# A change to a kernel

A Trainium2 kernel in raw Bass. Each change is traced through the code before it is run; then its result is given, and at the end why.

## The inputs

From the reference program:

~~~python
D_MODEL = 1024
BATCH = 1
SEQ = 512
DEPTH = 1
GRID_W = 64
CTX_LEN = 256
EPS = 1e-6
MLA_HEADS = 8
MLA_NOPE = 64
MLA_ROPE = 32
MLA_V_HEAD = 64
MLA_Q_LORA = 384
MLA_KV_LORA = 256
MLA_WIDTH = MLA_HEADS * MLA_V_HEAD
MLA_SCALE = (MLA_NOPE + MLA_ROPE) ** -0.5
ROPE_AXIS_DIM = MLA_ROPE // 2
ROPE_THETA = 10000.0
Q_BLOCK = 128
GLA_HEADS = 4
GLA_HEAD_K = 128
GLA_HEAD_V = 128
GLA_KEY = GLA_HEADS * GLA_HEAD_K
GLA_VALUE = GLA_HEADS * GLA_HEAD_V
GLA_QSCALE = GLA_HEAD_K ** -0.5
GATE_RANK = 16
GATE_NORM = 16.0
GLA_CHUNK = 64
D_FF = 2816
CONV_W = 3
IN_SPLITS = (MLA_Q_LORA, MLA_KV_LORA, MLA_ROPE, GLA_KEY, GLA_KEY, GLA_VALUE, GLA_VALUE, 2 * GATE_RANK, 2 * D_MODEL)
IN_COLS = sum(IN_SPLITS)
DEPTH_2 = 4
N_MIXERS = 3
N_A = (DEPTH_2 + 2) // 3
N_B = (DEPTH_2 + 1) // 3
N_C = DEPTH_2 // 3
D_RNN = 1280
A_HEADS = 16
A_HEAD_DIM = D_RNN // A_HEADS
A_CONV = 4
LRU_C = 8.0
D_SGU = D_MODEL
SGU_CHUNK = 128
SGU_GROUPS = 8
SGU_GROUP_DIM = D_SGU // SGU_GROUPS
C_CONV = 3
def setup_inputs(seed=0):
    out = dict(first_inputs(seed))
    for name, value in second_inputs(seed + 1).items():
        if name != "x":
            out[name + "_2"] = value
    return out
def setup_inputs(seed=0):
    import zlib
    import numpy as np
    out = dict(_drawn_inputs(seed))
    spreads = {}
    factors = {'b_ada': 2.752,
     'norm1_g': 3.047,
     'q_norm_g': 8.0,
     'kv_norm_g': 7.597,
     'gla_b_decay': 6.361,
     'gla_norm_g': 6.332,
     'conv_b': 39.556,
     'a_gate_a_b_2': 3.757,
     'norm2_g': 7.045}
    for name, (base, spread) in spreads.items():
        noise = np.random.default_rng([zlib.crc32(name.encode()), seed]).standard_normal(out[name].shape)
        drawn = base * np.exp(spread * noise) if base else spread * noise
        out[name] = jnp.asarray(drawn.astype(out[name].dtype))
    for name, factor in factors.items():
        out[name] = (out[name] * factor).astype(out[name].dtype)
    return out
~~~

## The kernel

This version passes the check below. Parts that the changes do not touch are left out, as marked.

~~~python
from contextlib import ExitStack
import numpy as np
import concourse.bass as bass
from concourse import mybir
F32 = mybir.dt.float32
F32R = mybir.dt.float32r
ALU = mybir.AluOpType
ACT = mybir.ActivationFunctionType
AX = mybir.AxisListType
P = 128
D = 1024
KT = D // P
# ... lines 13 to 18 left out
SLOTS = 4
BANKS = 4
TP = 8
LAYERS = 4
RT = 1280 // P
# ... lines 24 to 68 left out
    at, n = {part: OUT_AHEAD + i for i, part in enumerate(AHEAD)}, OUT_KVNORM + 2
    for name, i, count in gla_order():
        at[name, i] = n
# ... lines 72 to 99 left out
GROUP = 4
def unit_of(u):
    group, head, part = u // GROUP, u // 2 % 2, u % 2
# ... lines 103 to 105 left out
OUT_MERGE = OUT_ATT + 2 * UNITS
OUT_MIX = OUT_MERGE + 4 * KT
# ... lines 108 to 123 left out
def build(nc, io, names, upto=None, start_x=False):
    n_panels = io["weights"].shape[0]
    with ExitStack() as whole:
        def sem(name):
            return whole.enter_context(nc.semaphore(name))
        def sb(name, shape, dt=F32):
            return whole.enter_context(nc.sbuf_tensor(name, shape, dt))
        x = sb("x", [P, KT, T])
        h_hi = sb("h_hi", [P, KT, T], F32R)
        h_lo = sb("h_lo", [P, KT, T], F32R)
        w_raw = sb("w_raw", [P, SLOTS, TP * P])
        w_hi = sb("w_hi", [P, SLOTS, TP * P], F32R)
        w_lo = sb("w_lo", [P, SLOTS, TP * P], F32R)
        table = sb("table", [P, names["width"]])
        ones = sb("ones", [P, P])
# ... lines 139 to 141 left out
        square_sum, root, rstd = (norms[:, 2 + i, :] for i in range(3))
# ... lines 143 to 145 left out
        def col(name, i=0):
            return table[:, names[name] + i:names[name] + i + 1]
# ... lines 148 to 162 left out
        M = memory
        acc = whole.enter_context(nc.psum_tensor("acc", [P, BANKS, T], F32))
        stat = whole.enter_context(nc.psum_tensor("stat", [P, T], F32))
        side = whole.enter_context(nc.psum_tensor("side", [P, 3, T], F32))
        raw_in = [sem(f"raw_in{s}") for s in range(SLOTS)]
        hi_made = sem("hi_made")
        panel_made = sem("panel_made")
        panel_used = sem("panel_used")
        out_made = sem("out_made")
        out_taken = [sem(f"out_taken{b}") for b in range(BANKS)]
        const_in = sem("const_in")
        x_in = sem("x_in")
        squared = sem("squared")
        h_hi_made = sem("h_hi_made")
        summed = sem("summed")
# ... lines 178 to 183 stand in the diff
        rec_cl_exp = sem("rec_cl_exp")
        rec_cl_ln = sem("rec_cl_ln")
        rec_cl_made = sem("rec_cl_made")
        rec_tap = sem("rec_tap")
        rec_conv = sem("rec_conv")
        rec_hi_made = sem("rec_hi_made")
# ... lines 190 to 235 left out
        PE_NORMS = 0 if start_x else 2
# ... lines 237 to 243 left out
        def wait_made(eng, o, turn=None):
            eng.wait_ge(out_made, turn.value(o + 1) if turn else o + 1)
        def wait_taken(eng, o, turn=None):
# ... lines 247 to 256 left out
        with ExitStack() as first:
            def fb(name, shape, dt=F32):
                return first.enter_context(nc.sbuf_tensor(name, shape, dt))
# ... lines 260 to 271 left out
            with nc.sbuf_tensor("ada", [P, ADA_SLOTS, D], F32) as ada:
# ... lines 273 to 275 left out
            with ExitStack() as part:
                def fa(name, shape, dt=F32):
                    return part.enter_context(nc.sbuf_tensor(name, shape, dt))
                with ExitStack() as norm_part:
                    xc = norm_part.enter_context(nc.sbuf_tensor("xc", [P, KT, C], F32))
                    with nc.sbuf_tensor("ada_n", [P, 2, D], F32) as ada_n:
                        pass
                    norm_part.enter_context(nc.sbuf_tensor("ada_n_room", [P, 2, D], F32))
                    cvec = norm_part.enter_context(nc.sbuf_tensor("cvec", [P, D], F32))
                    norm_part.enter_context(nc.sbuf_tensor("mod_room", [P, D], F32))
                    mod_rows = norm_part.enter_context(nc.sbuf_tensor("mod_rows", [P, D], F32))
                    ada_more = norm_part.enter_context(nc.sbuf_tensor("ada_more", [P, ADA_FIRST - 2 - ADA_SLOTS, D], F32))
                with nc.sbuf_tensor("low_square", [P, QL * T + KVL * TC], F32) as low_square:
# ... lines 289 to 303 left out
                with nc.sbuf_tensor("zq_tail", [P, T], F32R) as zq_tail:
                    pass
                decay_w = fa("decay_w", [P, GH * P])
                with nc.sbuf_tensor("rope_q", [P, 2, T], F32) as rope_q:
# ... lines 308 to 313 left out
            with ExitStack() as part:
                om_hi = fa("om_hi", [P, 4, T], F32R)
                om_lo = fa("om_lo", [P, 4, T], F32R)
                with ExitStack() as att:
                    def ft(name, shape, dt=F32):
                        return att.enter_context(nc.sbuf_tensor(name, shape, dt))
# ... lines 320 to 322 left out
                    with nc.sbuf_tensor("kv_hi", [P, KVL, TC], F32R) as kv_hi:
# ... lines 324 to 434 left out
        def first_block_sp(sp, load_panel):
# ... lines 436 to 453 left out
            for n in range(SLOTS, 2 * SLOTS):
                sp.wait_ge(panel_made, n - SLOTS + 1)
                load_panel(sp, n % SLOTS, n)
            for i, m in enumerate(range(ADA_FIRST, 6 * KT)):
                load_ada(m)
                if i % 4 == 3:
# ... lines 460 to 466 stand in the diff
                for k in range(n):
                    slot, cols = next_tile()
                    if ready:
                        ready(k)
                    (ah, al), (bh, bl) = parts_a[k], parts_b[k]
                    mm(a[:, 0:wa], w_hi[:, slot, cols], ah, k == 0, False)
                    mm(a[:, 0:wa], w_hi[:, slot, cols], al, False, False)
                    mm(b[:, 0:wb], w_hi[:, slot, cols], bh, k == 0, False)
                    mm(b[:, 0:wb], w_hi[:, slot, cols], bl, False, False)
                    ia = mm(a[:, 0:wa], w_lo[:, slot, cols], ah, False, k == n - 1)
                    if k == n - 1:
                        ia.then_inc(out_made, 1)
                    ib = mm(b[:, 0:wb], w_lo[:, slot, cols], bh, False, k == n - 1)
                ib.then_inc(out_made, 1)
            h_parts = [(h_hi[:, k, :], h_lo[:, k, :]) for k in range(KT)]
# ... lines 482 to 490 left out
            def first_two():
                a, b = begin_out(), begin_out()
                pe.wait_ge(panel_made, 1)
                for k in range(KT + SECOND_LAG):
                    if k < KT:
                        cols = slice(P * k, P * k + P)
                        pe.wait_ge(h_lo_made, k + 1)
# ... lines 498 to 500 left out
                        if k == KT - 1:
                            ins.then_inc(out_made, 1)
                    j = k - SECOND_LAG
                    if j == 0:
                        pe.wait_ge(panel_made, 2)
                    if j >= 0:
                        cols = slice(P * j, P * j + P)
                        ins = mm(b, w_hi[:, 1, cols], h_hi[:, j, :], j == 0, False)
                        if j == KT - 1:
                            ins.then_inc(panel_used, 1)
                        mm(b, w_hi[:, 1, cols], h_lo[:, j, :], False, False)
                        ins = mm(b, w_lo[:, 1, cols], h_hi[:, j, :], False, j == KT - 1)
                ins.then_inc(out_made, 1)
                tile[0] += 2 * TP
            pe.wait_ge(silu_made, 1)
            for j in range(KT):
                ada_block(j)
                if j == 1:
                    pe.wait_ge(summed, KT)
                    pe.matmul(stat[:, :], ones[:, :], square_sum[:, :], start=True, stop=True).then_inc(first_stat, 1)
# ... lines 521 to 526 left out
            pe.wait_ge(root_made, 1)
            for k in range(KT):
                pe.wait_ge(squared, KT + k + 1)
                pe.matmul(stat[:, 0:C], ones[:, :], ctx_squares[:, k, :], start=(k == 0), stop=(k == KT - 1)).then_inc(summed, 1)
            for _ in range(QL - 2 + len(AHEAD)):
                project(h_parts)
            pe.wait_ge(h_lo_made, 2 * KT)
# ... lines 534 to 537 left out
            for k in range(KT):
# ... lines 539 to 542 left out
                for tb in range(KB):
# ... lines 544 to 548 left out
                    if k == KT - 1 and tb < 4:
                        ins.then_inc(out_made, 1)
# ... lines 551 to 553 left out
            def token_sums(tiles, n, at):
# ... lines 555 to 559 left out
                ins.then_inc(out_made, 1)
# ... lines 561 to 563 left out
            def gla_part(name, i):
# ... lines 565 to 569 left out
                if name == "gate":
# ... lines 571 to 575 left out
                    for c0, c1 in ((0, T), (T, TC)):
                        out = begin_out()
                        pe.matmul(out[:, 0:c1 - c0], decay_w[rows, P * h:P * h + P], glow[rows, c0:c1], start=True,
                                  stop=True).then_inc(out_made, 1)
                if name == "turned":
# ... lines 581 to 583 left out
                    for b0, b1 in ((0, 4), (4, KB)):
# ... lines 585 to 587 left out
                        ins.then_inc(out_made, 1)
# ... lines 589 to 612 left out
                if name == "sum":
# ... lines 614 to 617 left out
                    ins.then_inc(out_made, 1)
                if name == "spread":
                    pe.wait_ge(head_diag, i + 1)
                    out = begin_out()
                    pe.matmul(out[:, :], ones[:, :], square[:, i % 2, :], start=True, stop=True).then_inc(out_made, 1)
                if name == "keys":
                    pe.wait_ge(key_diag, 1)
                    for c0, c1 in ((0, T), (T, TC)):
                        out = begin_out()
                        pe.matmul(out[:, 0:c1 - c0], ones[:, :], key_spread[:, c0:c1], start=True, stop=True)\
                          .then_inc(out_made, 1)
# ... lines 629 to 664 left out
            for tb in range(KB):
# ... lines 666 to 672 left out
                ins.then_inc(out_made, 1)
            def scores(u):
                assert turn.out == out_scores(u)
                h, qb = unit_of(u)
                for c0, c1 in ((0, T), (T, TC)):
                    out = begin_out()
                    pe.matmul(out[:, 0:c1 - c0], q_t[0:QK, h, P * qb:P * qb + P], k_t[0:QK, h, c0:c1],
                              start=True, stop=True).then_inc(out_made, 1)
# ... lines 681 to 711 left out
            for u in range(UNITS):
# ... lines 713 to 716 left out
                if u == UNITS - 1:
                    project(h_parts)
                turn_probs(u)
            project(h_parts)
            values(UNITS // GROUP - 1, range(KB))
            assert turn.out == OUT_MERGE + 2
            for m in range(KT):
                if m:
                    project(h_parts)
                    project(h_parts)
                project([(om_hi[:, k, :], om_lo[:, k, :]) for k in range(4)],
                        (lambda k: pe.wait_ge(om_lo_made, k + 1)) if m == 0 else None)
                project([(og_hi[:, k, :], og_lo[:, k, :]) for k in range(4)],
                        (lambda k: pe.wait_ge(og_lo_made, k + 1)) if m == 0 else None)
# ... lines 731 to 741 stand in the diff
                    project([(ff_hi[:, group % 2, k, :], ff_lo[:, group % 2, k, :]) for k in range(n)],
                            (lambda k: pe.wait_ge(ff_lo_made, FF1_GROUPS[group][k] + 1)) if m == 0 else None)
            up(0)
            up(1)
            down(0)
            up(2)
            down(1)
            down(2)
            assert turn.out == FIRST_OUTS and tile[0] % TP == 0
        def first_block_act(act, feed):
# ... lines 752 to 767 left out
            def sq(k, norm, src):
                if norm != 1 and KT * norm + k >= 2:
                    act.wait_ge(summed, KT * norm + k - 1)
                w = sums(norm)
                act.activation(squares(norm, k), src[:, k, 0:w], ACT.Square).then_inc(squared, 1)
            def root_of(norm):
                if norm == 0:
                    act.wait_ge(first_stat, 1)
                elif norm == 1:
                    act.wait_ge(summed, 2 * KT)
                else:
                    act.wait_ge(stat_made, norm + 1 - PE_NORMS)
                if norm:
                    act.wait_ge(rstd_made, norm)
                w = sums(norm)
                act.activation(root[:, 0:w], stat[:, 0:w], ACT.Sqrt, bias=col("eps"), scale=1.0 / D).then_inc(root_made, 1)
# ... lines 784 to 792 left out
            act.wait_ge(rstd_made, 1)
            for k in range(KT):
                act.wait_ge(n_scaled_made, k + 1)
                act.activation(h_hi[:, k, :], x[:, k, :], ACT.Copy).then_inc(h_hi_made, 1)
# ... lines 797 to 802 left out
            def take_root(o, out, n, count):
                wait_made(act, o)
                act.activation(out, bank(o)[:, 0:P * n:P], ACT.Sqrt, bias=col("eps"), scale=1.0 / count).then_inc(out_taken[o % BANKS], 1)
# ... lines 806 to 833 left out
            act.wait_ge(h_lo_made, 2 * KT)
# ... lines 835 to 851 left out
            def gate_logs(u):
# ... lines 853 to 861 left out
                act.activation(ln[:, :], ln[:, :], ACT.Ln, bias=col("one")).then_inc(gla_ln, 1)
# ... lines 863 to 865 left out
            def sum_decays(u):
# ... lines 867 to 875 left out
                act.activation(ke[:, :], b_cum[:, 0:T], ACT.Exp, scale=-1.0 / GATE_NORM).then_inc(gla_e, 1)
            def head_square(h):
# ... lines 878 to 880 left out
                act.activation(square[:, h % 2, :], side[:, h % 2, :], ACT.Square).then_inc(gla_sq, 1)
# ... lines 882 to 903 left out
            for u in range(GLA_STEPS):
# ... lines 905 to 923 left out
                if u == GLA_STEPS - 3:
                    for k in range(QL):
                        act.activation(zq_hi[k], z_q[:, k, :], ACT.Copy, scale=col("q_norm", k)).then_inc(lr_hi, 1)
# ... lines 927 to 956 left out
            def exps(u):
# ... lines 958 to 961 left out
                for i, (c0, c1) in enumerate(((0, T), (T, TC))):
                    act.activation(prob[:, u % 2, c0:c1], bank(o + i)[:, 0:c1 - c0], ACT.Exp, scale=score_scale[:, 0, qb:qb + 1],
                                   bias=att_stat[:, u % 2, 1:2], accum_out=att_stat[:, u % 2, 2 + i:3 + i])\
                       .then_inc(out_taken[(o + i) % BANKS], 1)
            def pair_high(pair):
                act.wait_ge(att_o, pair + 1)
                act.activation(om_hi[:, pair, :], side[:, pair % 2, :], ACT.Copy).then_inc(om_hi_made, 1)
            exps(0)
            for u in range(UNITS):
# ... lines 971 to 977 left out
                act.activation(low_blocks[:, :, cols], side[:, 2, :].rearrange("p (b q) -> p b q", b=4), ACT.Copy)
                act.activation(high_blocks[:, :, cols], stat[:, 0:2 * P].rearrange("p (b q) -> p b q", b=2),
# ... lines 980 to 983 left out
            act.activation(rec_cl[:, 0, :], table[:, names["a_lambda"]:names["a_lambda"] + 2 * RT],
                           ACT.Exp, scale=-1.0).then_inc(rec_cl_exp, 1)
            act.wait_ge(rec_cl_exp, 1)
            act.activation(rec_cl[:, 1, :], rec_cl[:, 0, :], ACT.Ln, bias=col("one")).then_inc(rec_cl_ln, 1)
# ... lines 988 to 990 left out
                    act.wait_ge(mg_lo_made, m - 1)
                take(o, gate_m[:, m % 2, :], func=ACT.Sigmoid)
                take(o + 1, gate_g[:, m % 2, :], func=ACT.Sigmoid)
                act.wait_ge(mg_made, m + 1)
                act.activation(mg_hi[:, m, :], gate_m[:, m % 2, :], ACT.Copy).then_inc(mg_hi_made, 1)
# ... lines 996 to 1002 stand in the diff
            def high(group, i):
                j = FF1_GROUPS[group][i]
                wait_taken(act, out_ff_up(group) + 2 * i + 1)
                act.activation(ff_hi[:, group % 2, i, :], spare_bank[j % 2], ACT.Copy).then_inc(ff_hi_made, 1)
            def up(group):
# ... lines 1008 to 1016 left out
            for k in range(KT):
                wait_taken(act, o + k)
                act.wait_ge(summed, KT * NORM0 + k - 1)
                act.activation(spare_bank[k % 2], x[:, k, :], ACT.Square, scale=col("final1", k)).then_inc(squared, 1)
                if k:
                    act.wait_ge(own_summed, k)
                act.activation(side[:, 0, :], x[:, k, :], ACT.Square).then_inc(own_squared, 1)
# ... lines 1024 to 1026 left out
                act.activation(h_hi[:, k, :], x[:, k, :], ACT.Copy, scale=gain2[:, KT + k:KT + k + 1]).then_inc(h_hi_made, 1)
        last_of = [slice(CHUNK - 1, CHUNK), slice(0, 1)]
        def first_block_dve(dve, feed, feed_low):
# ... lines 1030 to 1037 left out
            def own(ins, s, count):
                ins.then_inc(s, 1)
                dve.wait_ge(s, count)
            def add_up(k, norm):
                w = sums(norm)
                dve.wait_ge(squared, KT * norm + k + 1)
                if k == 0:
                    if norm > PE_NORMS:
                        dve.wait_ge(stat_made, norm - PE_NORMS)
                    dve.tensor_copy(square_sum[:, 0:w], squares(norm, k)).then_inc(summed, 1)
                else:
                    dve.wait_ge(summed, KT * norm + k)
                    dve.tensor_tensor(square_sum[:, 0:w], squares(norm, k), square_sum[:, 0:w], ALU.add)\
                       .then_inc(summed, 1)
            def rstd_of(norm):
                w = sums(norm)
                dve.wait_ge(root_made, norm + 1)
                own(dve.reciprocal(rstd[:, 0:w] if norm < PE_NORMS else side[:, 0, :], root[:, 0:w]), rstd_made, norm + 1)
            def normed(norm, src, k):
                own(dve.tensor_tensor(src[:, k, :], src[:, k, :], rstd[:, 0:sums(norm)], ALU.mult), normed_made, KT * norm + k + 1)
            def modulated(n0, src, hi, lo, s):
                for k in range(KT + 1):
# ... lines 1060 to 1062 left out
                    if k:
                        dve.wait_ge(h_hi_made, n0 + k)
                        dve.tensor_tensor(lo[:, k - 1, :], src[:, k - 1, :], hi[:, k - 1, :].bitcast(F32),
                                          ALU.subtract).then_inc(h_lo_made, 1)
# ... lines 1067 to 1094 left out
            dve.wait_ge(h_lo_made, 2 * KT)
# ... lines 1096 to 1119 left out
            dve.tensor_copy(v_tok[:, 4, :], side[:, 1, :]).then_inc(side_taken, 1)
            dve.tensor_copy(v_tok[:, 5, :], side[:, 2, :]).then_inc(side_taken, 1)
# ... lines 1122 to 1290 left out
            for m in range(KT):
# ... lines 1292 to 1298 left out
                own(dve.tensor_tensor(gm, gm, gg, ALU.add), mg_made, m + 1)
                dve.wait_ge(mg_hi_made, m + 1)
                own(dve.tensor_tensor(mg_lo[:, m, :], gm, mg_hi[:, m, :].bitcast(F32), ALU.subtract), mg_lo_made, m + 1)
            dve.wait_ge(rec_cl_ln, 1)
            for i, scale in ((0, -16.0), (2, 8.0), (3, -8.0)):
                dve.tensor_scalar(rec_cl[:, i, :], rec_cl[:, 1, :], scale, None, ALU.mult).then_inc(rec_cl_made, 1)
            dve.wait_ge(x_in, 32 + 16 * KT)
            def gated_add(o, k, gate):
# ... lines 1307 to 1318 stand in the diff
                        dve.wait_ge(h_lo_made, 2 * KT + k - 1)
                    dve.scalar_tensor_tensor(out=spare_bank[k % 2], in0=x[:, k, :], scalar=gain2[:, k:k + 1], in1=side[:, 0, :],
                                             op0=ALU.mult, op1=ALU.mult).then_inc(n_scaled_made, 1)
                if k:
                    dve.wait_ge(h_hi_made, 2 * KT + k)
                    dve.scalar_tensor_tensor(out=h_lo[:, k - 1, :], in0=spare_bank[(k - 1) % 2], scalar=mod[:, 3 * KT + k - 1, 0:1],
                                             in1=h_hi[:, k - 1, :].bitcast(F32), op0=ALU.add, op1=ALU.subtract).then_inc(h_lo_made, 1)
            def grid(ap):
                return ap.rearrange("p (r c) -> p r c", r=GRID_H)
            def convolved(o, j):
                src, conv = grid(bank(o)), grid(ff_conv[:, j % 2, :])
                wait_made(dve, o)
                link(dve.tensor_scalar(conv, src, col("conv_w", FF1 * 4 + j), col("conv_b", j), ALU.mult, ALU.add))
# ... lines 1332 to 1361 left out
            def both_sums(k):
                scaled_sum, own_sum, own_square = square_sum[:, :], square[:, 0, :], side[:, 0, :]
                dve.wait_ge(squared, KT * NORM0 + k + 1)
                if k == 0:
                    dve.wait_ge(stat_made, NORM0 - PE_NORMS)
# ... lines 1367 to 1377 left out
                dve.scalar_tensor_tensor(out=h_lo[:, k, :], in0=x[:, k, :], scalar=gain2[:, KT + k:KT + k + 1],
                                         in1=h_hi[:, k, :].bitcast(F32), op0=ALU.mult, op1=ALU.subtract).then_inc(h_lo_made, 1)
# ... lines 1380 to 1395 left out
        def _(sp):
            sp.dma_start(table[:, :], io["table"]).then_inc(const_in, 16)
            sp.dma_start(ones[:, :], io["ones"]).then_inc(const_in, 16)
# ... lines 1399 to 1409 left out
            with sp.Fori(0, turns) as it:
                for slot in range(SLOTS):
                    sp.wait_ge(panel_made, it * SLOTS + (lead - SLOTS + slot + 1))
                    load_panel(sp, slot, it * SLOTS + (lead + slot))
            for n in range(lead + SLOTS * turns, n_panels):
                sp.wait_ge(panel_made, n - SLOTS + 1)
# ... lines 1416 to 1421 left out
        def _(pool):
            half = TP * P // 2
            def high(slot):
                pool.tensor_scalar(w_hi[:, slot, 0:half], w_raw[:, slot, 0:half], 1.0, 1.0, ALU.mult, ALU.mult)
                pool.tensor_scalar(w_hi[:, slot, half:], w_raw[:, slot, half:], 1.0, 1.0, ALU.mult, ALU.mult).then_inc(hi_made, 1)
            def low_then_high(slot, made, landed, used):
# ... lines 1428 to 1430 left out
                if used is not None:
                    pool.wait_ge(panel_used, used)
                pool.wait_ge(hi_made, made)
                pool.tensor_tensor(w_lo[:, slot, 0:half], w_raw[:, slot, 0:half], w_hi[:, slot, 0:half].bitcast(F32), ALU.subtract)
                pool.tensor_tensor(w_lo[:, slot, half:], w_raw[:, slot, half:], w_hi[:, slot, half:].bitcast(F32),
                                   ALU.subtract).then_inc(panel_made, 1)
# ... lines 1437 to 1451 left out
        def _(pe):
# ... lines 1453 to 1456 left out
            def next_tile():
                t = tile[0]
                tile[0] += 1
                slot = t // TP % SLOTS
                if t % TP == 0:
                    pe.wait_ge(panel_made, turn.value(t // TP + 1))
                    pending[0] = t >= TP
                return slot, slice(P * (t % TP), P * (t % TP) + P)
            def mm(out, lhs, rhs, start, stop, group=False):
                ins = pe.matmul(out, lhs, rhs, start=start, stop=stop, skip_group_check=group)
                if pending[0]:
                    ins.then_inc(panel_used, 1)
                    pending[0] = False
                return ins
            def skip_to_panel():
                while tile[0] % TP:
                    tile[0] += 1
            def begin_out():
                o = turn.out
                turn.out += 1
                if o >= BANKS:
                    v = o // BANKS
                    pe.wait_ge(out_taken[o % BANKS], turn.value(v, turn.rate // BANKS))
                return bank(o)
            def project(parts, ready=None):
                out = begin_out()
                for k, (hi, lo) in enumerate(parts):
                    slot, cols = next_tile()
                    if ready:
                        ready(k)
                    last = k == len(parts) - 1
                    mm(out, w_hi[:, slot, cols], hi, k == 0, False)
                    mm(out, w_hi[:, slot, cols], lo, False, False)
                    ins = mm(out, w_lo[:, slot, cols], hi, False, last)
                ins.then_inc(out_made, 1)
            h_parts = [(h_hi[:, k, :], h_lo[:, k, :]) for k in range(KT)]
            def down_in_two(parts, ready):
                outs = []
                for ks in (range(0, HALF), range(HALF, len(parts))):
                    for i in range(BANKS):
                        if ks[0] == 0:
                            outs.append(begin_out())
                        out = outs[i]
                        for k in ks:
                            slot, cols = next_tile()
# ... lines 1502 to 1505 left out
                            mm(out, w_hi[:, slot, cols], hi, k == 0, False)
                            mm(out, w_hi[:, slot, cols], lo, False, False)
                            ins = mm(out, w_lo[:, slot, cols], hi, False, last)
                        if last:
                            ins.then_inc(out_made, 1)
                for _ in range(BANKS, KT):
                    project(parts)
            def norm_sum(norm):
                pe.wait_ge(summed, KT * (norm + 1))
# ... lines 1515 to 1520 stand in the diff
                for half in range(2):
                    for m in range(HALF):
                        project(h_parts, ready_h(norm) if half == 0 and m == 0 else None)
                        if half == 0 and m == 0:
                            norm_sum(norm)
                            if inst == 0:
                                pe.wait_ge(own_summed, KT)
                                pe.matmul(side[:, 0, :], ones[:, :], square[:, 0, :], start=True, stop=True).then_inc(own_stat, 1)
                    for m in range(HALF * half, HALF * half + HALF):
                        for gate in range(2):
                            project([(M["rec_hi"][:, k, :], M["rec_lo"][:, k, :]) for k in BD[m]],
                                    lambda i, m=m: wait_taken(pe, rec_x_out(inst, BD[m][i])))
                    skip_to_panel()
                for m in range(RT):
                    project(h_parts)
                down_in_two([(M["rec_hi"][:, k, :], M["rec_lo"][:, k, :]) for k in range(RT)],
                            lambda k: wait_taken(pe, rec_y_out(inst, k)))
            def spatial(norm):
                for half in range(2):
                    outs = [begin_out() for _ in range(4)]
                    for k in range(KT):
# ... lines 1542 to 1544 left out
                        if half == 0:
                            pe.wait_ge(h_lo_made, KT * norm + k + 1 - H_SKIP)
# ... lines 1547 to 1549 left out
                        for tb in range(4):
# ... lines 1551 to 1554 left out
                            if k == KT - 1:
                                ins.then_inc(out_made, 1)
                    if half == 0:
                        pe.wait_ge(rstd_made, norm + 1)
# ... lines 1559 to 1563 left out
                for kind, g in SPATIAL_ORDER:
# ... lines 1565 to 1573 left out
                    ins.then_inc(out_made, 1)
# ... lines 1575 to 1585 left out
            def looped(parts):
                assert tile[0] % TP == 0
                with pe.Fori(0, 2) as it:
                    turn.it, turn.rate = it, SLOTS
                    for _ in range(SLOTS):
                        project(parts)
                turn.it = None
                turn.out += SLOTS
                tile[0] += SLOTS * TP
            def mlp(layer, norm):
                for j in range(8):
                    project(h_parts, ready_h(norm) if j == 0 else None)
                    if j == 0:
                        norm_sum(norm)
                for group in range(1, UG + 1):
                    if group < UG:
                        looped(h_parts)
                    pe.wait_ge(hid_lo_made, FF2 * layer + 8 * group)
                    half = (group - 1) % 2
# ... lines 1605 to 1611 stand in the diff
                (lambda n: recurrent(layer // 3, n), spatial, short_conv)[layer % 3](norm)
# ... lines 1613 to 1619 stand in the diff
                x_ready(k)
                if KT * norm + k >= 2:
                    act.wait_ge(summed, KT * norm + k - 1)
                act.activation(squares(norm, k), x[:, k, :], ACT.Square).then_inc(squared, 1)
                if gain is not None:
                    if k == 0 and h_free:
                        wait_made(act, h_free - 1)
                    act.activation(h_hi[:, k, :], x[:, k, :], ACT.Copy, scale=col(*gain_at(gain, k))).then_inc(h_hi_made, 1)
            def norm_root(norm):
                act.wait_ge(stat_made, norm + 1 - PE_NORMS)
                if norm:
                    act.wait_ge(rstd_made, norm)
                act.activation(root[:, :], stat[:, :], ACT.Sqrt, bias=col("eps_eps" if norm == NORM0 else "eps"), scale=1.0 / D)\
                   .then_inc(root_made, 1)
            def recurrent(inst, layer, norm):
# ... lines 1635 to 1641 left out
                def gates(o, m):
                    wait_made(act, o)
                    act.activation(M["rec_a"][:, m, :], bank(o), ACT.Sigmoid,
                                   bias=col("a_gate_a_b", RT * inst + m)).then_inc(out_taken[o % BANKS], 1)
                    wait_made(act, o + 1)
                    act.activation(bank(o + 1), bank(o + 1), ACT.Sigmoid,
                                   bias=col("a_gate_x_b", RT * inst + m)).then_inc(rec_ig, 1)
                def decays(done, gate_o):
                    for i in range(HALF + 1):
                        if i < HALF:
# ... lines 1652 to 1656 left out
                            act.activation(M["rec_u"][:, i, :], a, ACT.Tanh, scale=rec_cl[:, 2, m:m + 1]).then_inc(rec_tanh, 1)
                            act.activation(decay_square()[i], a, ACT.Exp, scale=rec_cl[:, 0, m:m + 1]).then_inc(rec_tanh, 1)
                        if i:
# ... lines 1660 to 1662 left out
                            act.activation(a, a, ACT.Exp, scale=rec_cl[:, 3, m:m + 1]).then_inc(rec_decay, 1)
                def roots(done, part):
                    for i in part:
                        act.wait_ge(rec_ratio, done + i + 1)
                        act.activation(s_at[i], M["rec_u"][:, i, :], ACT.Sqrt).then_inc(rec_sqrt, 1)
# ... lines 1668 to 1674 left out
                if inst == 0:
                    act.wait_ge(own_stat, 1)
                    act.activation(square[:, 1, :], side[:, 0, :], ACT.Sqrt, bias=col("eps"), scale=1.0 / D).then_inc(own_root, 1)
# ... lines 1678 to 1708 left out
            def spatial(layer, norm):
# ... lines 1710 to 1714 left out
                for half in range(2):
                    for tb in range(4):
                        wait_made(act, o)
                        act.activation(M["sgu_v"][:, tb, 512 * half:512 * half + 512], bank(o), ACT.Gelu_apprx_tanh,
                                       scale=M["sgu_stat"][:, 0, tb:tb + 1]).then_inc(out_taken[o % BANKS], 1)
# ... lines 1720 to 1727 left out
                act.activation(M["sgu_stat"][:, 2, :], M["sgu_stat"][:, 1, :], ACT.Sqrt, bias=col("eps"),
                               scale=1.0 / D).then_inc(sgu_root, 1)
# ... lines 1730 to 1762 left out
            def gain_at(gain, k):
                name, layer = gain
                return name, KT * layer + k
            if start_x:
                act.wait_ge(const_in, CONSTS)
                for k in range(KT):
                    feed(k, NORM0, ("norm_mix", 0), lambda k: act.wait_ge(x_in, 16 * KT), None)
            else:
                first_block_act(act, feed)
            norm = NORM0
            for layer in range(LAYERS)[:upto]:
                (lambda l, n: recurrent(l // 3, l, n), spatial, short_conv)[layer % 3](layer, norm)
                o = mix_down(layer)
                for k in range(KT):
                    feed(k, norm + 1, ("norm_mlp", layer), lambda k: wait_taken(act, o + k), o)
                mlp(layer, norm + 1)
                norm += 2
                o = mlp_down(layer)
# ... lines 1781 to 1787 stand in the diff
                dve.wait_ge(squared, KT * norm + k + 1)
                if k == 0:
                    if norm > PE_NORMS:
                        dve.wait_ge(stat_made, norm - PE_NORMS)
                    dve.tensor_copy(square_sum[:, :], squares(norm, k)).then_inc(summed, 1)
                else:
                    dve.wait_ge(summed, KT * norm + k)
                    dve.tensor_tensor(square_sum[:, :], squares(norm, k), square_sum[:, :], ALU.add).then_inc(summed, 1)
                return h
            def feed_low(k, norm, gain):
                name, layer = gain
                dve.wait_ge(h_hi_made, KT * norm + k + 1 - H_SKIP)
                dve.scalar_tensor_tensor(out=h_lo[:, k, :], in0=x[:, k, :], scalar=col(name, KT * layer + k),
                                         in1=h_hi[:, k, :].bitcast(F32), op0=ALU.mult, op1=ALU.subtract).then_inc(h_lo_made, 1)
            def norm_rstd(norm):
                dve.wait_ge(root_made, norm + 1)
                dve.reciprocal(rstd[:, :], root[:, :]).then_inc(rstd_made, 1)
                dve.wait_ge(rstd_made, norm + 1)
            def add_to_x(o, k, turn=None):
                wait_made(dve, o, turn)
                tile = x[:, k, :] if turn is None else x[:, bass.ds(turn.it * SLOTS + k, 1), :].rearrange("p a t -> p (a t)")
                dve.tensor_tensor(tile, bank(o), tile, ALU.add).then_inc(out_taken[o % BANKS], 1)
# ... lines 1810 to 1813 left out
            def recurrent(inst, layer, norm):
# ... lines 1815 to 1818 left out
                def scaled_bank(o, made_sem):
                    wait_made(dve, o)
                    dve.tensor_tensor(bank(o), bank(o), rstd[:, :], ALU.mult).then_inc(made_sem, 1)
                def convolved(o, m):
# ... lines 1823 to 1826 left out
                    for back in range(A_TAPS):
                        tap = w[A_TAPS - 1 - back]
                        dve.wait_ge(rec_tap, n0 + back + 1)
                        if back == 0:
                            dve.tensor_scalar(acc_, xr, tap, col("a_conv_b", first + m), ALU.mult, ALU.add).then_inc(rec_tap, 1)
# ... lines 1832 to 1862 left out
                def first_norm(i):
                    if i == 0:
                        dve.wait_ge(own_root, 1)
                        dve.reciprocal(square[:, 1, :], square[:, 1, :]).then_inc(own_rstd, 1)
# ... lines 1867 to 1934 left out
            def spatial(layer, norm):
# ... lines 1936 to 1942 left out
                dve.tensor_copy(M["sgu_stat"][:, 0, :], side[:, 0, 0:4]).then_inc(sgu_col_taken, 1)
                o += 8
                dve.wait_ge(sgu_root, 1)
                dve.reciprocal(M["sgu_stat"][:, 3, :], M["sgu_stat"][:, 2, :]).then_inc(sgu_norm, 1)
# ... lines 1947 to 1950 left out
                for kind, g in SPATIAL_ORDER:
                    if kind == "u":
                        wait_made(dve, o)
                        dve.tensor_tensor(M["sgu_u"][:, g, :], bank(o), rstd[:, :], ALU.mult).then_inc(out_taken[o % BANKS], 1)
# ... lines 1955 to 1973 left out
            def short_conv(layer, norm):
# ... lines 1975 to 1978 left out
                for m in range(KT):
# ... lines 1980 to 1984 left out
                    dve.tensor_tensor(g, bank(o), rstd[:, :], ALU.mult).then_inc(out_taken[o % BANKS], 1)
                    taken(o)
                    wait_made(dve, o + 1)
                    dve.tensor_tensor(xv, bank(o + 1), rstd[:, :], ALU.mult).then_inc(out_taken[(o + 1) % BANKS], 1)
# ... lines 1989 to 1999 left out
                    dve.tensor_tensor(b, bank(o + 2), rstd[:, :], ALU.mult).then_inc(out_taken[(o + 2) % BANKS], 1)
# ... lines 2001 to 2021 left out
            def mlp(layer, norm):
# ... lines 2023 to 2028 left out
                for group in range(1, UG + 1):
                    if group < UG:
# ... lines 2031 to 2035 left out
                        dve.wait_ge(hid_lo_made, FF2 * layer + 8 * (group + 1))
                        with dve.Fori(0, 2) as it:
                            turn.it = it
                            for k in range(SLOTS):
                                add_to_x(o + k, k, turn)
                        o += 8
# ... lines 2042 to 2054 stand in the diff
                for k in range(KT):
                    feed(k, NORM0)
                    feed_low(k, NORM0, ("norm_mix", 0))
            else:
                first_block_dve(dve, feed, feed_low)
            norm = NORM0
            for layer in range(LAYERS)[:upto]:
                o = (lambda l, n: recurrent(l // 3, l, n), spatial, short_conv)[layer % 3](layer, norm)
                assert o == mix_down(layer)
                add_and_feed(o, norm + 1, ("norm_mlp", layer))
                o = mlp(layer, norm + 1)
                assert o == mlp_down(layer)
# ... lines 2067 to 2075 stand in the diff
def packed(tiles):
    n = len(tiles)
    pad = -n % TP
    if pad:
        tiles = np.concatenate([tiles, np.zeros((pad, P, P), tiles.dtype)])
    return tiles.reshape(-1, TP, P, P).transpose(0, 2, 1, 3)
def moving(w, k0, kt, c0, cols):
    part = w[P * k0:P * (k0 + kt), c0:c0 + cols]
    return part.reshape(kt, P, cols // P, P).transpose(0, 2, 1, 3).reshape(-1, P, P)
def block_diagonal(gate_w, m, k):
    tile = np.zeros((P, P), gate_w.dtype)
# ... lines 2087 to 2135 left out
    return np.asarray(a).reshape(-1, P).T
def second_table(g):
    return {
        "norm_mix": features(g["norm_mix_g_2"]), "norm_mlp": features(g["norm_mlp_g_2"]),
        "last_g": features(g["final_norm_g_2"]), "a_conv_w": features(g["a_conv_w_2"]),
        "a_conv_b": features(g["a_conv_b_2"]), "a_gate_a_b": features(g["a_gate_a_b_2"]),
# ... lines 2142 to 2147 stand in the diff
    s = np.arange(P)
    return {
        "ones": np.ones((P, P), np.float32),
        "sgu_mask": (s[:, None] <= s[None, :]).astype(np.float32),
        "sgu_w": w_s.transpose(2, 0, 1), "sgu_bias": np.broadcast_to(bias[None], (P, SG, P)),
    }
def input_columns(w_in):
    sizes = {"q": 384, "kv": 256, "rope": ROPE, "gq": 512, "gk": 512, "gv": 512, "gr": 512, "glow": 32, "gates": 2 * D}
    out, at = {}, 0
# ... lines 2157 to 2161 left out
def first_block_panels(g):
    w = input_columns(g["w_in"][0])
    zero = np.zeros((D, 16), w["q"].dtype)
# ... lines 2165 to 2174 left out
    out.append(packed(np.concatenate([panels_by_column(uq, 0, QL, m) for m in range(HEADS)])))
    ukv = g["w_ukv"][0].reshape(KVL * P, HEADS, 2, 64)
    uk, uv = (ukv[:, :, i].reshape(KVL * P, HEADS * 64) for i in range(2))
    out.append(packed(np.concatenate([panels_by_column(uk, 0, KVL, m) for m in range(HEADS // 2)])))
# ... lines 2179 to 2181 left out
        out.append(packed(np.concatenate([panels_by_column(g[n][0], 0, 4, m) for n in ("w_br_mla", "w_br_gla")])))
# ... lines 2183 to 2196 left out
def ada_tile(w, m):
    if m < ADA_FIRST:
        pair, group = m // ADA_GROUPS, m % ADA_GROUPS
        part = w[2 * P * pair:2 * P * (pair + 1), T * group:T * (group + 1)]
# ... lines 2201 to 2212 left out
    same = s // CHUNK == c // CHUNK
# ... lines 2214 to 2217 left out
    tiles = lambda a: np.asarray(a).T.reshape(KT, P, -1).transpose(1, 0, 2)
# ... lines 2219 to 2232 left out
    columns = first_table(g) | second_table(g)
    names, width = {}, 0
    for name, part in columns.items():
# ... lines 2236 to 2249 left out
~~~

## The check

Each version is built for the chip and then run in the instruction-level simulator with its race detector on. The run must end, and the outputs must be finite and agree with the reference within bounds. A version can fail by a data race, a semaphore race, a deadlock, NaN or inf, wrong values, a read of memory that it has not written, or a refusal by the build. The simulator fills memory that was never written with NaN and refuses most reads of bytes that still belong to an earlier tile.

## Change 1, to the kernel above

~~~diff
--- before.py
+++ after.py
@@ -178,6 +178,7 @@
         h_lo_made = sem("h_lo_made")
         stat_made = sem("stat_made")
         root_made = sem("root_made")
+        quarter_rstd = sem("quarter_rstd")
         rstd_made = sem("rstd_made")
         hid_hi_made = sem("hid_hi_made")
         hid_lo_made = sem("hid_lo_made")
@@ -460,7 +461,7 @@
                     n = 2 * SLOTS + i // 4
                     sp.wait_ge(panel_made, n - SLOTS + 1)
                     load_panel(sp, n % SLOTS, n)
-        def first_block_pe(pe, turn, next_tile, mm, begin_out, project, tile, norm_sum, skip_to_panel):
+        def first_block_pe(pe, turn, next_tile, mm, begin_out, project, tile, norm_sum, skip_to_panel, quarter_norm):
             def both(parts_a, parts_b, wa, wb, ready=None):
                 a, b = begin_out(), begin_out()
                 n = len(parts_a)
@@ -731,11 +732,34 @@
             for m in range(KT):
                 project([(mg_hi[:, k, :], mg_lo[:, k, :]) for k in range(KT)],
                         (lambda k: pe.wait_ge(mg_lo_made, k + 1)) if m == 0 else None)
-            norm_sum(2)
+            quarter_norm(2, 0)
+            def first_up():
+                a, b = begin_out(), begin_out()
+                for k in range(KT):
+                    pe.wait_ge(h_lo_made, 2 * KT + k + 1)
+                    slot, cols = next_tile()
+                    mm(a, w_hi[:, slot, cols], h_hi[:, k, :], k == 0, False)
+                    mm(a, w_hi[:, slot, cols], h_lo[:, k, :], False, False)
+                    ins = mm(a, w_lo[:, slot, cols], h_hi[:, k, :], False, k == KT - 1)
+                    if k == 0:
+                        pe.wait_ge(panel_made, tile[0] // TP + 2)
+                    if k == KT - 1:
+                        ins.then_inc(out_made, 1)
+                    slot = (slot + 1) % SLOTS
+                    ins = mm(b, w_hi[:, slot, cols], h_hi[:, k, :], k == 0, False)
+                    if k == KT - 1:
+                        ins.then_inc(panel_used, 1)
+                    mm(b, w_hi[:, slot, cols], h_lo[:, k, :], False, False)
+                    ins = mm(b, w_lo[:, slot, cols], h_hi[:, k, :], False, k == KT - 1)
+                ins.then_inc(out_made, 1)
+                tile[0] += TP
             def up(group):
                 for j in FF1_GROUPS[group]:
+                    if j == 0:
+                        first_up()
+                        continue
                     for part in range(2):
-                        project(h_parts, (lambda k: pe.wait_ge(h_lo_made, 2 * KT + k + 1)) if j == 0 and part == 0 else None)
+                        project(h_parts)
             def down(group):
                 n = len(FF1_GROUPS[group])
                 for m in range(KT):
@@ -996,7 +1020,9 @@
             for k in range(KT):
                 wait_taken(act, OUT_MIX + k)
                 sq(k, 2, x)
-            root_of(2)
+            act.wait_ge(stat_made, 3 - PE_NORMS)
+            act.wait_ge(rstd_made, 2)
+            act.activation(root[:, 0:P], stat[:, 0:P], ACT.Sqrt, bias=col("eps"), scale=1.0 / D).then_inc(root_made, 1)
             for k in range(KT):
                 act.wait_ge(n_scaled_made, 2 * KT + k + 1)
                 act.activation(h_hi[:, k, :], spare_bank[k % 2], ACT.Identity, bias=mod[:, 3 * KT + k, 0:1]).then_inc(h_hi_made, 1)
@@ -1307,12 +1333,12 @@
                 wait_made(dve, o)
                 take(dve.scalar_tensor_tensor(out=x[:, k, :], in0=bank(o), scalar=mod[:, gate * KT + k, 0:1], in1=x[:, k, :],
                                               op0=ALU.mult, op1=ALU.add), o)
-            for k in range(KT + 1):
-                if k < KT:
-                    gated_add(OUT_MIX + k, k, 2)
-                if k:
-                    add_up(k - 1, 2)
-            rstd_of(2)
+            for k in range(KT):
+                gated_add(OUT_MIX + k, k, 2)
+                add_up(k, 2)
+            dve.wait_ge(root_made, 3)
+            own(dve.reciprocal(root[:, 0:P], root[:, 0:P]), quarter_rstd, 1)
+            dve.wait_ge(rstd_made, 3)
             for k in range(KT + 1):
                 if k < KT:
                     if k >= 2:
@@ -1515,6 +1541,18 @@
                 if norm:
                     pe.wait_ge(root_made, norm)
                 pe.matmul(stat[:, :], ones[:, :], square_sum[:, :], start=True, stop=True).then_inc(stat_made, 1)
+            def quarter_norm(norm, nth):
+                pe.wait_ge(summed, KT * (norm + 1))
+                pe.wait_ge(root_made, norm)
+                for g in range(4):
+                    ins = pe.matmul(stat[32 * g:32 * g + 32, 0:P], ones[:, 0:32], square_sum[:, P * g:P * g + P], start=True, stop=True,
+                                    tile_position=(0, 32 * g))
+                ins.then_inc(stat_made, 1)
+                pe.wait_ge(quarter_rstd, nth + 1)
+                for g in range(4):
+                    ins = pe.matmul(side[:, 0, P * g:P * g + P], col("quarter", g).to_broadcast([P, P]), root[:, 0:P],
+                                    start=True, stop=True)
+                ins.then_inc(rstd_made, 1)
             def ready_h(norm):
                 return lambda k: pe.wait_ge(h_lo_made, KT * norm + k + 1 - H_SKIP)
             def recurrent(inst, norm):
@@ -1605,7 +1643,7 @@
                     looped([(M["hid_hi"][:, half, k, :], M["hid_lo"][:, half, k, :]) for k in range(8)])
             pe.wait_ge(const_in, CONSTS)
             if not start_x:
-                first_block_pe(pe, turn, next_tile, mm, begin_out, project, tile, norm_sum, skip_to_panel)
+                first_block_pe(pe, turn, next_tile, mm, begin_out, project, tile, norm_sum, skip_to_panel, quarter_norm)
             norm = NORM0
             for layer in range(LAYERS)[:upto]:
                 assert turn.out == first_out["mix", layer]
@@ -1613,7 +1651,7 @@
                 assert turn.out == first_out["mlp", layer]
                 mlp(layer, norm + 1)
                 norm += 2
-            norm_sum(norm)
+            quarter_norm(norm, 1)
         @block.scalar
         def _(act):
             def feed(k, norm, gain, x_ready, h_free):
@@ -1781,7 +1819,9 @@
                 last = layer == len(range(LAYERS)[:upto]) - 1
                 for k in range(KT):
                     feed(k, norm, None if last else ("norm_mix", layer + 1), lambda k: wait_taken(act, o + k), o)
-            norm_root(norm)
+            act.wait_ge(stat_made, norm + 1 - PE_NORMS)
+            act.wait_ge(rstd_made, norm)
+            act.activation(root[:, 0:P], stat[:, 0:P], ACT.Sqrt, bias=col("eps"), scale=1.0 / D).then_inc(root_made, 1)
         @block.vector
         def _(dve):
             def feed(k, norm, h=True):
@@ -2042,13 +2082,17 @@
                 taken(o - 1)
                 return o
             def add_and_feed(o, norm, gain):
+                if gain is None:
+                    for k in range(KT):
+                        add_to_x(o + k, k)
+                        feed(k, norm)
+                    return
                 for k in range(KT + 1):
                     if k < KT:
                         add_to_x(o + k, k)
                     if k:
                         feed(k - 1, norm)
-                        if gain is not None:
-                            feed_low(k - 1, norm, gain)
+                        feed_low(k - 1, norm, gain)
             dve.wait_ge(const_in, CONSTS)
             if start_x:
                 dve.wait_ge(x_in, 16 * KT)
@@ -2067,9 +2111,11 @@
                 norm += 2
                 last = layer == len(range(LAYERS)[:upto]) - 1
                 add_and_feed(o, norm, None if last else ("norm_mix", layer + 1))
-            norm_rstd(norm)
+            dve.wait_ge(root_made, norm + 1)
+            dve.reciprocal(root[:, 0:P], root[:, 0:P]).then_inc(quarter_rstd, 1)
+            dve.wait_ge(rstd_made, norm + 1)
             for k in range(KT):
-                dve.scalar_tensor_tensor(out=x[:, k, :], in0=x[:, k, :], scalar=col("last_g", k), in1=rstd[:, :],
+                dve.scalar_tensor_tensor(out=x[:, k, :], in0=x[:, k, :], scalar=col("last_g", k), in1=side[:, 0, :],
                                          op0=ALU.mult, op1=ALU.mult).then_inc(scaled, 1)
 def panels_by_column(w, k0, kt, m):
     return w[P * k0:P * (k0 + kt), P * m:P * (m + 1)].reshape(kt, P, P)
@@ -2142,6 +2188,7 @@
         "a_gate_x_b": features(g["a_gate_x_b_2"]), "a_lambda": features(g["a_lambda_2"]),
         "b_norm_g": features(g["b_norm_g_2"]), "c_conv_w": features(g["c_conv_w_2"]),
         "eps": np.full((P, 1), EPS, np.float32), "eps_eps": np.full((P, 1), EPS * EPS, np.float32), "one": np.ones((P, 1), np.float32),
+        "quarter": np.eye(P, dtype=np.float32)[:, 0:P:32],
     }
 def second_constants(g):
     w_s, bias = g["b_w_s_2"][0], g["b_s_bias_2"][0]
~~~

### Trace

1. Hunks in order.
- New semaphore `quarter_rstd`.
- `first_block_pe` takes `quarter_norm`.
- `norm_sum(2)` becomes `quarter_norm(2, 0)`. `first_up` interleaves the two outputs of `j == 0` over two panels, touching `panel_made`, `panel_used`, `out_made` and `h_lo_made`.
- ACT: `root_of(2)` becomes a Sqrt over `stat[:, 0:P]` into `root[:, 0:P]`.
- DVE: `add_up(k, 2)` follows `gated_add` without lag. The reciprocal runs in place on `root[:, 0:P]` and increments `quarter_rstd`; DVE waits on `rstd_made` 3.
- `quarter_norm`: four column-tiled matmuls into `stat`, four into `side[:, 0, :]`; PE increments `rstd_made`.
- The call passes `quarter_norm`; the final `norm_sum(norm)` becomes `quarter_norm(norm, 1)`.
- ACT: the final root over 128 columns.
- `add_and_feed` has no lag when `gain is None`.
- The final DVE reciprocal runs in place, and the scaling reads `side[:, 0, :]`.
- Table entry `quarter`, shape [128, 4].

2. Values of `quarter_norm`. Matmul g computes `ones[:, 0:32].T @ square_sum[:, 128g:128g+128]` into partitions 32g..32g+31, so `stat[32g+r, c]` holds the sum for token 128g+c. T is 512, since each `side` row is one bank and the loop covers 4·128 columns. All 128 partitions × 128 columns are written, exactly what the Sqrt reads. `np.eye(P)[:, 0:P:32]` keeps columns 0, 32, 64, 96, so `col("quarter", g)` is one-hot at partition 32g. With lhsT[k, m] = quarter[k, g], the output is `root[32g, c]`, the rstd of token 128g+c, placed at column 128g+c on every partition. The other rows contribute 0 times a finite value. The final bias is `eps`, as `norm_root` gave for any norm other than `NORM0`.

3. PSUM flags. The Trainium skill page "PSUM — Partial Sum Buffer" states that a first matmul clears the written-bits, not the data, over its bank in the quadrants it writes. The four `stat` matmuls sit in four quadrants. The four `side[:, 0]` matmuls share a bank and all quadrants, but each has `start=True, stop=True` and disjoint columns, so nothing accumulates and earlier columns keep their data.

4. Operand legality. The Trainium skill page "TensorE: Matmul & The Clock Gate" requires the tile position to match the start partitions: row 0 for the operands, column 32g for `stat[32 * g:...]`, with 96 among the allowed values. That matches `tile_position=(0, 32 * g)`. The broadcast lhsT has dim 0 stepping partitions and a zero step along the free dim, in plain F32. The Trainium skill does not say whether a stationary operand may have a zero step, so this stays an open build risk with no printed line against it.

5. Counts at norm 2. `stat_made`: ACT waits 3 − 2 = 1, given by the last `stat` matmul; matmuls complete in program order per the TensorE page. `root_made` reaches 3 after this Sqrt. `rstd_made` was 2 from DVE's `rstd_of(0)` and `rstd_of(1)`; the third increment now comes from PE. Can it mix with DVE's? PE waits on `quarter_rstd` 1, which DVE gives after its own wait for `rstd_made` 2, so it is strictly third. DVE waits for 3 before any later increment to 4. At the end PE waits `quarter_rstd` 2; DVE's final reciprocal is the second increment and follows `norm_rstd`'s wait for `rstd_made` = norm. With `start_x` true the second increment would not exist, but the default is False. No cycle: summed → stat → root → quarter_rstd → rstd_made.

6. `root` hazards. ACT writes `root[:, 0:P]` after `rstd_made` ≥ norm, so the previous reciprocal has finished reading. DVE reads after `root_made` norm+1; PE reads after `quarter_rstd`. The next write of `root`, `norm_root(3)`, waits `rstd_made` 3, which now fires when PE has finished reading `root`. `stat` is overwritten only after `pe.wait_ge(root_made, norm)`.

7. `side[:, 0]` at norm 2. Before, DVE wrote it by reciprocal; now PE does. Earlier users include attention's `pair_high` reads on ACT, DVE reads and PE writes there. ACT's Sqrt comes later on a strict FIFO queue, and `om_hi_made` → `om_lo_made` → PE's waits order those reads before the merge. `side[:, 0]` is a separate bank from `stat` and from `side[:, 1:3]`. DVE reads it after `rstd_made` 3. The later ACT write `activation(side[:, 0, :], x[:, k, :], Square)` comes after the waits on `h_hi_made`/`n_scaled_made` as before. The definition of `squares` and `spare_bank` is left out. If `squares(2, k)` lie in `side`, the wait `summed` 24 covers all their reads before PE writes.

8. `side[:, 0]` at the end. Is it still in use by the last layer? Layer 3 is `recurrent(1, ...)`, which still uses it through `scan_input()` on ACT and DVE; `own_stat` applies only to `inst == 0`, and the spatial read of `side[:, 0, 0:4]` is in layer 1. PE waits for `summed` KT·(norm+1), which follows every `add_to_x` of the last MLP, and for `quarter_rstd` 2, which follows all DVE work. ACT's work precedes its Sqrt, whose completion gates the reciprocal. The write is ordered behind everything.

9. Removed lag. DVE: `gated_add(k)` increments `out_taken`; ACT `wait_taken(act, OUT_MIX + k)` then squares, waiting `summed` 16+k−1; DVE waits `squared` 16+k+1. For k=0: squared 17, summed becomes 17. For k=2: ACT needs summed 17, already given. For k=7: needs 22, given by add_up(5). No cycle. The last `feed` is the same with gain None, and x is read by ACT only after `out_taken`.

10. `first_up` panels. Is `tile[0]` panel-aligned? The preceding `project` calls use 8 tiles each, merge steps 8+8+4+4, and the code ends with `tile[0] % TP == 0`; the old code used tiles t0..t0+7 for part 0 and t0+8..t0+15 for part 1, so with t0 = 8n those are panels n and n+1. At k=0 `next_tile` waits `panel_made` n+1 and sets `pending`; the first `mm` increments `panel_used` to n, releasing panel n−1. Then `tile[0]` = 8n+1, so the wait is n+2, the count for panel n+1. Can the pool make it? It needs panels n−3 and n−2 released, and both already are. Bank b reads slot+1 with the same `cols`. After eight tiles `tile[0] += TP` gives 8n+16.

11. `panel_used` timing. The increment to n+1 sits on b's first matmul at k=7, issued after a's last read of `w_lo[:, slot]`; in-order completion makes it safe. Panel n+1 is released by the first matmul of panel n+2. `pending` is False there, so no instruction carries two increments. The count matches the old one, two per two panels.

12. Banks. Both `begin_out` waits come first: `out_taken` for outputs o−4 and o−3, mix outputs taken by `gated_add` before the norm. `out_made` is incremented for a, then b, the old order. `h_lo_made` 17..24 is waited per k, covering `h_hi` too, since `h_lo` needs `h_hi_made`.

13. Weighing. No race, cycle or wrong value follows from the printed lines. The riskiest new access is PE's write of `side[:, 0, :]`, closed on the read side by `dve.wait_ge(rstd_made, 3)` and on the write side by `pe.wait_ge(quarter_rstd, nth + 1)`. The remaining risk is a build refusal of the broadcast lhsT or an unseen use of `side`. The version should pass.

Verdict before the run: it passes the check (chance of passing: 70 in 100).

### Result

The version passed the check. It also gave the right result on a Trainium2 chip.

## Why change 1 passed

A near version failed with a data race:

~~~text
PsumBankConflict: PSUM bank conflict (core 0): PE WRITE(side) and the earlier PE WRITE(side) both use PSUM bank 5, partitions 0-31, and nothing orders them: the earlier instruction is PE instruction #2380 and engine PE is only synchronized with PE instructions through #2379. PSUM collision: two Tensor Engine matmuls from different row tiles (stationary operands at SBUF partitions 0 and 32, tiling mode 32x128) write the same PSUM bank quadrant (partitions 0-127 and 0-127) without ordering. The PE array runs different row tiles of one tiling mode concurrently; on trn2 this is NRT error 1004 (PSUM_COLLISION) at 4 or more fp32 columns per matmul and silently wrong sums at 1-2 columns.
[cut]
~~~

From that version to this one:

~~~diff
--- before.py
+++ after.py
@@ -1551,6 +1551,6 @@
                 pe.wait_ge(quarter_rstd, nth + 1)
                 for g in range(4):
-                    ins = pe.matmul(side[:, 0, P * g:P * g + P], ones[32 * g:32 * g + 1, :], root[32 * g:32 * g + 1, 0:P],
-                                    start=True, stop=True, tile_position=(32 * g, 0))
+                    ins = pe.matmul(side[:, 0, P * g:P * g + P], col("quarter", g).to_broadcast([P, P]), root[:, 0:P],
+                                    start=True, stop=True)
                 ins.then_inc(rstd_made, 1)
             def ready_h(norm):
@@ -2189,4 +2189,5 @@
         "b_norm_g": features(g["b_norm_g_2"]), "c_conv_w": features(g["c_conv_w_2"]),
         "eps": np.full((P, 1), EPS, np.float32), "eps_eps": np.full((P, 1), EPS * EPS, np.float32), "one": np.ones((P, 1), np.float32),
+        "quarter": np.eye(P, dtype=np.float32)[:, 0:P:32],
     }
 def second_constants(g):
~~~

The most fragile place is the second loop of `quarter_norm`, where four matmuls write `side[:, 0, P * g:P * g + P]`: four column ranges of one PSUM bank, on all 128 partitions, with no wait between them.

The near version read `ones[32 * g:32 * g + 1, :]` and `root[32 * g:32 * g + 1, 0:P]` with `tile_position=(32 * g, 0)`, so each g ran in its own row tile. The message names two PE writes of `side` in bank 5, with stationary operands at partitions 0 and 32, likely g = 0 and g = 1. The deciding rule is in the message and in the Trainium skill page "PSUM — Partial Sum Buffer": different row tiles may not access one bank at the same time, and software must order them. Disjoint columns do not help. With 128 fp32 columns per matmul, the message gives error 1004 on trn2; no chip run of the near version is shown.

This version uses `col("quarter", g).to_broadcast([P, P])` against `root[:, 0:P]`. All four matmuls start at partition 0 and span 128 rows, so no two row tiles exist. The one-hot columns of `np.eye(P, dtype=np.float32)[:, 0:P:32]` select partition 32g by value instead. The `stat` loop uses column tiles on disjoint quadrants, which the same page allows.

The trace in hindsight. Step 2 showed that the one-hot lhsT yields `root[32g, c]`, and steps 5 to 8 ordered `side[:, 0]` against ACT and DVE. Step 3 noted that the four `side` matmuls share a bank but tested only the written-bits; neither it nor step 4 asked whether they ran in different row tiles, the risk that broke the near version. The pass and the chip run settle step 4's doubt about the zero-step stationary operand. Step 7 rested on the left-out `squares`, `spare_bank` and attention lines; step 10's alignment and step 2's T = 512 were inferred from partly printed code.

To carry over. When a change adds back-to-back matmuls into one PSUM bank, check the start partition and row count of each stationary operand: different row tiles of one tiling mode writing the same bank quadrant without ordering collide even at disjoint columns, while full 128-row matmuls or column tiles on separate quadrants do not.
